# A change to a kernel

A Trainium2 kernel in raw Bass for eight cores. Each change is traced through the code before it is run; then its result is given, and at the end why.

## The inputs

From the reference program:

~~~python
D_MODEL = 1024
BATCH = 32
SEQ = 2048
DEPTH = 1
CHUNK = 64
EPS = 1e-6
D_FF = 4 * D_MODEL
SGU_BLOCK = 128
SGU_GROUPS = 8
SGU_WIDTH = D_MODEL
SGU_GDIM = SGU_WIDTH // SGU_GROUPS
SSM_INNER = 2 * D_MODEL
SSM_HEADDIM = 64
SSM_HEADS = SSM_INNER // SSM_HEADDIM
SSM_GROUPS = 8
SSM_HPG = SSM_HEADS // SSM_GROUPS
SSM_STATE = 128
SSM_CONV = 4
SSM_CONV_DIM = SSM_INNER + 2 * SSM_GROUPS * SSM_STATE
SSM_CHUNK = CHUNK
IN_WIDTHS = (SGU_WIDTH, SGU_WIDTH, SSM_INNER, SSM_CONV_DIM, SSM_HEADS, D_MODEL, D_MODEL)
IN_DIM = sum(IN_WIDTHS)
IN_SPLITS = [int(s) for s in np.cumsum(IN_WIDTHS)[:-1]]
kernel_name = "hybrid_gmlp_ssd_macaron_block"
def setup_inputs(seed: int = 0) -> dict:
    key = jax.random.key(seed)
    ks = jax.random.split(key, 24)
    f32 = jnp.float32
    nrm = lambda k, shape, s: jax.random.normal(k, shape, f32) * s
    gain = lambda k, shape: 1.0 + 0.02 * jax.random.normal(k, shape, f32)
    dt = jnp.exp(jax.random.uniform(ks[13], (DEPTH, SSM_HEADS), f32, np.log(1e-3), np.log(1e-1)))
    return {
        "x": jax.random.normal(ks[0], (BATCH, SEQ, D_MODEL), f32),
        "ffn1_norm": gain(ks[1], (DEPTH, D_MODEL)),
        "ffn1_w_in": nrm(ks[2], (DEPTH, D_MODEL, 2 * D_FF), D_MODEL ** -0.5),
        "ffn1_w_out": nrm(ks[3], (DEPTH, D_FF, D_MODEL), D_FF ** -0.5),
        "mix_norm": gain(ks[4], (DEPTH, D_MODEL)),
        "w_in": nrm(ks[5], (DEPTH, D_MODEL, IN_DIM), D_MODEL ** -0.5),
        "sgu_ln_g": gain(ks[6], (DEPTH, SGU_WIDTH)),
        "sgu_ln_b": nrm(ks[7], (DEPTH, SGU_WIDTH), 0.02),
        "sgu_w_s": nrm(ks[8], (DEPTH, SGU_GROUPS, SGU_BLOCK, SGU_BLOCK), SGU_BLOCK ** -0.5),
        "sgu_b_s": gain(ks[9], (DEPTH, SGU_GROUPS, SGU_BLOCK)),
        "conv_w": nrm(ks[10], (DEPTH, SSM_CONV, SSM_CONV_DIM), SSM_CONV ** -0.5),
        "conv_b": nrm(ks[11], (DEPTH, SSM_CONV_DIM), 0.02),
        "dt_bias": dt + jnp.log(-jnp.expm1(-dt)),
        "a_log": jnp.log(jax.random.uniform(ks[12], (DEPTH, SSM_HEADS), f32, 1.0, 16.0)),
        "d_skip": gain(ks[14], (DEPTH, SSM_HEADS)),
        "ssm_norm": gain(ks[15], (DEPTH, SSM_INNER)),
        "w_a": nrm(ks[16], (DEPTH, SGU_WIDTH, D_MODEL), SGU_WIDTH ** -0.5),
        "w_b": nrm(ks[17], (DEPTH, SSM_INNER, D_MODEL), SSM_INNER ** -0.5),
        "w_o": nrm(ks[18], (DEPTH, D_MODEL, D_MODEL), D_MODEL ** -0.5),
        "ffn2_norm": gain(ks[19], (DEPTH, D_MODEL)),
        "ffn2_w_in": nrm(ks[20], (DEPTH, D_MODEL, 2 * D_FF), D_MODEL ** -0.5),
        "ffn2_w_out": nrm(ks[21], (DEPTH, D_FF, D_MODEL), D_FF ** -0.5),
        "final_norm": gain(ks[22], (D_MODEL,)),
    }
~~~

## The kernel

This version passes the check below. Parts that the changes do not touch are left out, as marked.

~~~python
import collections
import numpy as np
import concourse.bass as bass
import concourse.mybir as mybir
F32 = mybir.dt.float32
BF16 = mybir.dt.bfloat16
AF = mybir.ActivationFunctionType
ALU = mybir.AluOpType
AX = mybir.AxisListType
PAGE = 256
_ESZ = {F32: 4, BF16: 2}
class Buf:
    __slots__ = ("last_w", "readers", "excl")
    def __init__(self, excl=False):
        self.last_w = None
        self.readers = []
        self.excl = excl
class Acc:
    __slots__ = ("ap", "bufs")
    def __init__(self, ap, bufs):
        self.ap = ap
        self.bufs = bufs
    def v(self, f):
        return Acc(f(self.ap), self.bufs)
    def bc(self, shape, axis):
        return Acc(self.ap.unsqueeze(axis).to_broadcast(shape), self.bufs)
    def n(self):
        return int(np.prod(self.ap.shape[1:]))
class Tn:
    def __init__(self, handle, space, off, shape, dtype, pages):
        self.t = handle
        self.space = space
        self.off = off
        self.shape = list(shape)
        self.dtype = dtype
        self.esz = _ESZ[dtype]
        self.pages = pages
        st = []
        s = 1
        for d in reversed(self.shape[1:]):
            st.append(s)
            s *= d
        self.strides = list(reversed(st))
# ... lines 44 to 69 left out
        for jj in range(j - 1, -1, -1):
# ... lines 71 to 81 left out
        bufs = []
# ... lines 83 to 94 left out
class Mem:
    def __init__(self, nc):
        self.nc = nc
        self.base = (nc.sbuf_base + 255) // 256 * 256
        self.top = nc.sbuf_top
        self.cur = self.base
        self.sb_pages = {}
        self.ps_pages = {}
        self.n = 0
        self.ps = nc.alloc_psum_tensor("psall", [128, 4096], F32)
    def at(self, name, shape, dtype, off):
        self.n += 1
        size = int(np.prod(shape[1:])) * _ESZ[dtype]
        assert self.base + off + size <= self.top, (name, off, size, self.top - self.base)
        h = self.nc.alloc_sbuf_tensor_at("%s_%d" % (name, self.n), list(shape), dtype, offset=self.base + off)
        return Tn(h, "sb", self.base + off, shape, dtype, self.sb_pages)
    def alloc(self, name, shape, dtype):
        size = int(np.prod(shape[1:])) * _ESZ[dtype]
        off = self.cur - self.base
        self.cur += (size + 255) // 256 * 256
        assert self.cur <= self.top, ("SBUF overflow", name, self.cur - self.base, self.top - self.base)
        return self.at(name, shape, dtype, off)
    def used(self):
        return self.cur - self.base
    def psum(self, bank, nbanks=1, dtype=F32, shape=None):
        ap = self.ps[:, bank * 512:(bank + nbanks) * 512]
        n = nbanks * 512
        if dtype != F32:
            ap = ap.bitcast(dtype)
            n = n * 4 // _ESZ[dtype]
        return PsView(ap, bank, nbanks, dtype, n, self.ps_pages, shape)
class PsView:
    def __init__(self, ap, bank, nbanks, dtype, n, pages, shape):
        self.ap0 = ap
        self.bufs = []
        for b in range(bank, bank + nbanks):
            if b not in pages:
                pages[b] = Buf(excl=True)
            self.bufs.append(pages[b])
        if shape is not None:
            names = " ".join("d%d" % i for i in range(len(shape)))
            kw = {"d%d" % i: s for i, s in enumerate(shape)}
            self.ap0 = ap.rearrange("p (%s) -> p %s" % (names, names), **kw)
    def __getitem__(self, idx):
        return Acc(self.ap0[idx], self.bufs)
class DramBuf:
    def __init__(self):
        self.buf = Buf()
    def acc(self, ap):
        return Acc(ap, [self.buf])
_ACT_SETS = {
# ... lines 146 to 150 left out
HOP = 0.15
TABLE = 1.3
class Op:
    __slots__ = ("eng", "fn", "reads", "writes", "dma", "cost", "func", "deps", "sem_key", "sig", "sig_val", "start", "end")
    def __init__(self, eng, fn, reads, writes, cost, dma=None, func=None):
        self.eng = eng
        self.fn = fn
        self.reads = reads
        self.writes = writes
        self.dma = dma
        self.cost = cost
        self.func = func
        self.deps = ()
        self.sem_key = None
        self.sig = False
        self.sig_val = 0
        self.start = 0.0
        self.end = 0.0
class Task:
    __slots__ = ("gen", "prio", "head", "hold", "banks", "bias")
    def __init__(self, gen, prio, bias=0.0):
        self.gen = gen
        self.bias = bias
        self.prio = prio if isinstance(prio, tuple) else (prio, prio)
        self.head = None
        self.hold = None
        self.banks = 0
class Banks:
    def __init__(self, free):
        self.free = list(free)
        self.queue = []
    def give(self, b):
        self.free.append(b)
class Sched:
    ENGS = ("pe", "act", "dve", "pool", "sp")
    def __init__(self, banks):
        self.streams = {e: [] for e in self.ENGS}
        self.efree = {e: 0.0 for e in self.ENGS}
        self.pipe = 0.0
        self.table = "silu"
        self.banks = banks
        self.tasks = []
# ... lines 193 to 238 left out
    def serves(self, func):
        for k in ("silu", "gelu", "exp", "lnexp"):
            if func in _ACT_SETS[k]:
                return k
        raise KeyError(func)
    def ready(self, ops):
        eng = ops[0].eng
        t = self.efree[eng]
        for op in ops:
            for d in self.deps_of(op):
                e = d.end + (HOP if d.eng != eng or d.dma is not None else 0.0)
                if e > t:
                    t = e
        f = ops[0].func
        if f is not None and f not in _ACT_SETS[self.table]:
            t += TABLE
        return t
    def spawn(self, gen, prio, bias=0.0):
        t = Task(gen, prio, bias)
        self.tasks.append(t)
        self.advance(t, None)
# ... lines 260 to 266 left out
        t.banks = 0
# ... lines 268 to 276 left out
    def run(self):
        while self.tasks:
# ... lines 279 to 297 left out
            if best is None:
                assert not self.tasks, "the tasks wait for each other"
                break
            t = best[1]
# ... lines 302 to 304 left out
    def emit(self, nc):
# ... lines 306 to 320 left out
        for k in sorted(cnt):
            sems[k] = nc.alloc_semaphore(name="s_%s_%s" % k)
        with nc.Block() as block:
            def run(e):
                def body(eng):
                    waited = {}
                    for op in self.streams[e]:
# ... lines 328 to 338 left out
                        if op.sig:
                            bi.then_inc(sems[op.sem_key], 16 if op.dma is not None else 1)
                return body
            block.tensor(run("pe"))
# ... lines 343 to 346 left out
def _dve(n, rate=1):
    return (n / rate + 151) / 960
def _actc(n, ptrs=0):
    return 0.18 + n * 0.000833 + 0.09 * ptrs
def _poolc(n):
    return 0.12 + n * 0.00205
def mm(out, lhsT, rhs, start, stop):
    n = rhs.n()
    cost = (max(n, 150) * (4 if rhs.ap.dtype == F32 else 1) / 2400) + 0.003
    return Op("pe", lambda e: e.matmul(out.ap, lhsT=lhsT.ap, rhs=rhs.ap, start=start, stop=stop), [lhsT, rhs], [out], cost)
def transpose(out, in_, ident):
    return Op("pe", lambda e: e.transpose(out.ap, in_.ap, ident.ap), [in_, ident], [out], 0.13 if in_.ap.dtype == F32 else 0.066)
def act(out, in_, func, scale=1.0, bias=None, accum=None):
    reads, writes, kw, ptrs = [in_], [out], {}, 0
    if isinstance(scale, Acc):
        reads.append(scale)
        kw["scale"] = scale.ap
        ptrs += 1
    elif scale != 1.0:
        kw["scale"] = scale
    if isinstance(bias, Acc):
        reads.append(bias)
        kw["bias"] = bias.ap
        ptrs += 1
    elif bias is not None:
        kw["bias"] = bias
    if accum is not None:
        writes.append(accum)
        kw["accum_out"] = accum.ap
        ptrs += 1
    return Op("act", lambda e: e.activation(out=out.ap, in_=in_.ap, func=func, **kw), reads, writes, _actc(in_.n(), ptrs), func=func.name)
def tt(eng, out, a, b, op, rate=1):
    c = (0.62 if op == ALU.pow else 0) + _poolc(out.n()) if eng == "pool" else _dve(out.n(), rate)
    return Op(eng, lambda e: e.tensor_tensor(out=out.ap, in0=a.ap, in1=b.ap, op=op), [a, b], [out], c)
def stt(out, a, s, b, op0, op1):
    reads = [a, b]
    sc = s
    if isinstance(s, Acc):
        reads.append(s)
        sc = s.ap
    return Op("dve", lambda e: e.scalar_tensor_tensor(out=out.ap, in0=a.ap, scalar=sc, in1=b.ap, op0=op0, op1=op1), reads, [out],
              _dve(out.n()) + 0.05)
def tsc(out, a, s1, op0, s2=None, op1=None, rate=1):
    reads = [a]
    v1, v2 = s1, s2
    if isinstance(s1, Acc):
        reads.append(s1)
        v1 = s1.ap
    if isinstance(s2, Acc):
        reads.append(s2)
        v2 = s2.ap
    kw = {} if op1 is None else {"op1": op1}
    return Op("dve", lambda e: e.tensor_scalar(out=out.ap, in0=a.ap, scalar1=v1, scalar2=v2, op0=op0, **kw), reads, [out], _dve(out.n(), rate) + 0.05)
def copy(eng, out, in_, rate=1):
    if eng == "act":
        return act(out, in_, AF.Copy)
    return Op(eng, lambda e: e.tensor_copy(out.ap, in_.ap), [in_], [out], _dve(out.n(), rate))
def dma(out, in_, key, nbytes, eng="sp"):
    return Op(eng, lambda e: e.dma_start(out=out.ap, in_=in_.ap), [in_], [out], nbytes / 300e3, dma=key)
D = 1024
KC = 8
TT = 512
NBLK = 4
FF = 4096
EPS = 1e-6
UNIT = 4096
C_U, C_V, C_Z, C_X, C_DT, C_GA, C_GB = 0, 1024, 2048, 4096, 8192, 8224, 9248
C_B, C_C = C_X + 2048, C_X + 3072
P_FFN1, P_MIX, P_FFN2, P_FIN, P_CW, P_CB, P_SSMG, P_LNG, P_LNB = 0, 8, 16, 24, 32, 160, 192, 208, 216
NCPP = 224
B_DTB, B_ALOG, B_DSK, B_BS, B_FIN = 0, 32, 64, 96, 96 + 1024
NBCS = B_FIN + 1024
W_SHAPES = {"ffn1_w_in": (D, 2 * FF), "ffn1_w_out": (FF, D), "w_in": (D, 10272), "w_a": (D, D), "w_b": (2 * D, D),
            "w_o": (D, D), "ffn2_w_in": (D, 2 * FF), "ffn2_w_out": (FF, D)}
def ffn_units(p):
    out = []
    for half in range(2):
        for i in range(8):
            c = 2048 * half + 256 * i
            out.append(((p + "_w_in", 0, 8, c, 256), (p + "_w_in", 0, 8, FF + c, 256)))
        for hf in range(2):
            for u2 in range(2):
                out.append(((p + "_w_out", 16 * half + 8 * u2, 8, 512 * hf, 512),))
    return out
def mix_units():
    out = [(("w_in", 0, 8, C_DT, 32),)]
    for q in range(4):
        out.append((("w_in", 0, 8, C_X + 512 * q, 512),))
        out.append((("w_in", 0, 8, C_B + 256 * q, 256), ("w_in", 0, 8, C_C + 256 * q, 256)))
    for c in (C_U, C_V):
        out += [(("w_in", 0, 8, c + 512 * i, 512),) for i in range(2)]
    out += [(("w_a", 0, 8, 512 * i, 512),) for i in range(2)]
    out += [(("w_b", 0, 8, 256 * i, 256), ("w_b", 8, 8, 256 * i, 256)) for i in range(4)]
    out += [(("w_o", 0, 8, 512 * i, 512),) for i in range(2)]
    return out
def gate_units():
    return [(("w_in", 0, 8, c + 512 * i, 512),) for c, k in ((C_Z, 4), (C_GA, 2), (C_GB, 2)) for i in range(k)]
def build_nc(n_seq, seq_len):
    ntok = n_seq * seq_len
    tps = seq_len // TT
    ntiles = n_seq * tps
    nc = bass.Bass("TRN2", target_bir_lowering=False)
    x_d = nc.dram_tensor("x", [ntok, D], F32, kind="ExternalInput").ap()
    out_d = nc.dram_tensor("out", [ntok, D], F32, kind="ExternalOutput").ap()
    W = {k: nc.dram_tensor(k, list(s), F32, kind="ExternalInput").ap() for k, s in W_SHAPES.items()}
    cpp_d = nc.dram_tensor("cpp", [128, NCPP], F32, kind="ExternalInput").ap()
    bcs_d = nc.dram_tensor("bcs", [128, NBCS], F32, kind="ExternalInput").ap()
    wst_d = nc.dram_tensor("wst", [128, 8, 128], F32, kind="ExternalInput").ap()
    U1, U2, UM, UG = ffn_units("ffn1"), ffn_units("ffn2"), mix_units(), gate_units()
    units = U1 + U2 + UM + UG
    place = {u: i for i, u in enumerate(units)}
    wscr = nc.dram_tensor("wscr", [len(units), 128, UNIT], BF16).ap()
    h1_d = nc.dram_tensor("h1scr", [ntok, D], F32).ap()
    h2_d = nc.dram_tensor("h2scr", [ntok, D], F32).ap()
    wscr_b = [DramBuf() for _ in units]
    def blocks():
        return [[DramBuf() for _ in range(NBLK)] for _ in range(ntiles)]
    x_b, h1_b, h2_b, out_b = blocks(), blocks(), blocks(), blocks()
    def rows(d, bufs, t, b):
        r = t * TT + 128 * b
        return bufs[t][b].acc(d[r:r + 128, :])
    M = Mem(nc)
    S = Sched(Banks([4, 5, 6, 7]))
# ... lines 470 to 482 left out
    hcb = M.alloc("hcb", [128, 32, 3], F32)
    stats = [M.alloc("stats%d" % i, [128, 8], F32) for i in range(6)]
    nF = M.alloc("nF", [128, 8, 512], BF16)
    nM = M.alloc("nM", [128, 8, 512], BF16)
    actb = M.alloc("actb", [128, 16, 512], BF16)
    ringF_t = [M.alloc("ringF%d" % i, [128, UNIT], BF16) for i in range(3)]
    ringM_t = [M.alloc("ringM%d" % i, [128, UNIT], BF16) for i in range(2)]
    ringG_t = [M.alloc("ringG", [128, UNIT], BF16)]
    sg = [M.alloc("sg%d" % i, [128, 512], F32) for i in range(2)]
    hF = [M.alloc("hF%d" % i, [128, D], F32) for i in range(4)]
    xinF = [M.alloc("xinF%d" % i, [128, D], F32) for i in range(2)]
    xinM = [M.alloc("xinM%d" % i, [128, D], F32) for i in range(1)]
    fsq = M.alloc("fsq", [128, D], BF16)
    Sst = M.alloc("Sst", [128, 2048], F32)
    S_bf = [M.alloc("S_bf%d" % i, [128, 512], BF16) for i in range(2)]
    ygT = M.alloc("ygT", [128, 16, 512], BF16)
    w0 = M.used()
    xs = [M.alloc("xs%d" % i, [128, 4, 512], BF16) for i in range(2)]
    BT = [M.alloc("BT%d" % i, [128, 2, 512], BF16) for i in range(2)]
    CT = [M.alloc("CT%d" % i, [128, 2, 512], BF16) for i in range(2)]
# ... lines 503 to 506 left out
    EM = [M.alloc("EM%d" % i, [128, 8, 128], BF16) for i in range(2)]
    t1 = [M.alloc("t1_%d" % i, [128, 512], F32) for i in range(2)]
    w1 = M.used()
    cbm = M.alloc("cbm", [128, 2, 128], BF16)
    zs = [M.alloc("zs%d" % i, [128, 512], BF16) for i in range(2)]
    td = M.alloc("td", [128, 512], F32)
    yg = M.alloc("yg", [128, 512], BF16)
    acc = [M.alloc("acc%d" % i, [128, 512], F32) for i in range(2)]
    hct = M.at("hct", [128, 32, 3], F32, acc[0].off - M.base)
    xo = M.alloc("xo", [128, 2, 512], BF16)
    sm = M.alloc("sm", [128, 7, 128], F32)
    ugl = M.at("ugl", [128, 8, 512], BF16, w0)
    v_ln = M.at("v_ln", [128, 4, D], BF16, w0 + 8192)
    tb = M.at("tb", [128, 8, 512], F32, w0)
    hM = [M.at("hM%d" % i, [128, D], F32, w0 + 4096 * i) for i in range(4)]
    o = w0 + 16384
    vg = [M.at("vg%d" % i, [128, D], F32, o + 4096 * i) for i in range(4)]
    merged = M.at("merged", [128, 8, 512], BF16, o)
    sgt = [M.at("sgt%d" % i, [128, 512], F32, o + 8192 + 2048 * i) for i in range(2)]
    ftmp = M.at("ftmp", [128, 4, 128], F32, o + 12288)
    gtmp = M.at("gtmp", [128, 512], F32, o + 14336)
    bst = M.at("bst", [128, 4, 2, 6], F32, o + 16384)
    bmv = M.at("bmv", [128, 4, 4], F32, o + 16640)
    assert o + 16896 <= w1, (o + 16896, w1)
    init_a = M.at("init_a", [128, 8, 128], F32, w0)
    init_b = M.at("init_b", [128, 8, 128], F32, w0 + 4096)
    ones_b = M.at("ones_b", [128, 128], BF16, w0 + 8192)
    tk = collections.defaultdict(int)
    def psum(b, dtype=F32, shape=None):
        return M.psum(b, 1, dtype, shape)
    class Ring:
        def __init__(self, name, bufs, seq):
            self.name, self.bufs, self.todo, self.seq = name, bufs, seq, []
            self.loaded = self.taken = 0
            self.freed = set(range(-len(bufs), 0))
            self.kept = set()
        def load(self):
            n = len(self.bufs)
            for u in self.todo:
                if u is None:
                    yield can_pick
                    pick()
                    continue
                k = len(self.seq)
                self.seq.append(u)
                slot = k % n
                yield lambda k=k: k - n in self.freed and (k < n or k - n in self.kept)
                ui = place[u]
                dst = self.bufs[slot]
                size = sum(p[2] * p[4] for p in u)
                if tk["w", ui] == 0:
                    tk["w", ui] = 1
                    at = 0
                    for pi, (w, k0, kn, c0, cols) in enumerate(u):
                        d = dst[:, at:at + kn * cols].v(lambda a, kn=kn: a.rearrange("p (k n) -> p k n", k=kn))
                        s = Acc(W[w][128 * k0:128 * (k0 + kn), c0:c0 + cols].rearrange("(k p) n -> p k n", p=128), [])
                        yield dma(d, s, "c%s%d_%d" % (self.name, slot, pi), kn * cols * 128 * 6, "pool")
                        at += kn * cols
                    self.loaded = k + 1
                    S.spawn(self.keep(k, ui, slot, size), 3)
                else:
                    self.kept.add(k)
                    yield dma(dst[:, 0:size], wscr_b[ui].acc(wscr[ui, :, 0:size]), "l%s%d" % (self.name, slot), size * 256)
                    self.loaded = k + 1
        def keep(self, k, ui, slot, size):
            yield dma(wscr_b[ui].acc(wscr[ui, :, 0:size]), self.bufs[slot][:, 0:size], "k%s%d" % (self.name, slot), size * 256)
            self.kept.add(k)
        def take(self):
            k = self.taken
            self.taken += 1
            yield lambda: self.loaded > k
            return View(self.bufs[k % len(self.bufs)], self.seq[k], k)
        def release(self, u):
            self.freed.add(u.k)
    class View:
        def __init__(self, t, u, k):
            self.t = t
            self.k = k
            self.at = []
            o = 0
            for p in u:
                self.at.append((o, p[4]))
                o += p[2] * p[4]
        def sl(self, part, kc, a, b):
            o, cols = self.at[part]
            o += kc * cols
            return self.t[:, o + a:o + b]
    seq = []
    count = {1: 0, 2: 0}
    def can_pick():
        return count[1] < ntiles or tk["wo"] > count[2]
    def pick():
        ahead = count[1] - tk["wo"]
        kind = 1 if count[1] < ntiles and (ahead < 2 or tk["wo"] <= count[2]) else 2
        seq.append((kind, count[kind]))
        count[kind] += 1
    def ffn_stream():
        for f in range(2 * ntiles):
            yield None
            yield from (U1 if seq[f][0] == 1 else U2)
    ringF = Ring("f", ringF_t, ffn_stream())
    ringM = Ring("m", ringM_t, UM * ntiles)
    ringG = Ring("g", ringG_t, UG * ntiles)
    def setup():
        yield dma(cpp[:], Acc(cpp_d, []), "c0", 1000)
        yield dma(bcs[:], Acc(bcs_d[:, 0:96], []), "c1", 1000)
        yield dma(gfin[:], Acc(bcs_d[:, B_FIN:B_FIN + D], []), "c2", 1000)
        yield dma(init_a[:], Acc(bcs_d[:, B_BS:B_BS + 1024].rearrange("p (g t) -> p g t", g=8), []), "c3", 1000)
        yield dma(init_b[:], Acc(wst_d, []), "c4", 1000)
        for dst, val in ((ones_f, 1.0), (ones_b, 1.0), (mhalf, -0.5)):
            yield Op("pool", lambda e, dst=dst, val=val: e.memset(dst[:].ap, val), [], [dst[:]], 0.2)
        for dst, pat, cm, cmp in ((tri_b, 1, -1, ALU.is_ge), (tri_f, 1, -1, ALU.is_ge), (strict_b, -1, 1, ALU.is_gt), (ident_b, 1, -1, ALU.is_equal), (ident_f, 1, -1, ALU.is_equal)):
            yield Op("pool", lambda e, dst=dst, pat=pat, cm=cm, cmp=cmp: e.affine_select(
                out=dst[:].ap, in_=ones_f[:].ap, pattern=[[pat, 128]], compare_op=cmp, fill=0.0, base=0, channel_multiplier=cm),
                [ones_f[:]], [dst[:]], 0.3)
        al = bcs[:, B_ALOG:B_ALOG + 32]
        yield act(al, al, AF.Exp)
        yield tsc(al, al, -1.0, ALU.mult)
        yield copy("dve", WsT[:], init_b[:])
        yield Op("dve", lambda e: e.memset(WsT[64:128, :, 0:64].ap, 0.0), [], [WsT[:]], 0.5)
        for hh in range(2):
            b, = yield 1
            ps = psum(b, F32, [4, 128])
            yield mm(ps[:], ones_b[:], WsT[:, 4 * hh:4 * hh + 4, :], True, True)
            for g4 in range(4):
                g = 4 * hh + g4
                yield stt(Kc[:, g, :], ps[:, g4, :], cpp[:, P_LNB + g:P_LNB + g + 1], init_a[:, g, :], ALU.mult, ALU.add)
            S.banks.give(b)
        tk["setup"] = 1
    def rms(src, st):
        yield act(fsq[:], src, AF.Square, accum=st[:, 0:1])
        yield tsc(st[:, 1:2], st[:, 0:1], 1.0 / D, ALU.mult, EPS, ALU.add)
        yield tt("pool", st[:, 2:3], st[:, 1:2], mhalf[:, 0:1], ALU.pow)
    def norm_a(name, total, known, job, xin, st):
        k = 0
        n = len(xin)
        for i in range(total):
            yield lambda: known(i)
            srcs, ready = job(i)
            for b in range(NBLK):
                x = xin[k % n]
                yield lambda b=b: ready(b) and tk[name + "b"] > k - n
                yield dma(x[:], srcs[b], "x%s%d" % (name, k % n), 524288)
                yield from rms(x[:], st)
                yield tsc(x[:], x[:], st[:, 2:3], ALU.mult, rate=2)
                k += 1
                tk[name + "a"] = k
    def norm_b(name, total, gain_of, free, xin, dst):
        k = 0
        for i in range(total):
            yield lambda: free(i) and tk[name + "a"] > k
            gain = gain_of(i)
            for b in range(NBLK):
                yield lambda: tk[name + "a"] > k
                for hh in range(2):
                    bk, = yield 1
                    ps = psum(bk, F32, [4, 128])
                    yield [transpose(ps[:, c, :], xin[k % len(xin)][:, 512 * hh + 128 * c:512 * hh + 128 * c + 128], ident_f[:]) for c in range(4)]
                    g0 = gain + 4 * hh
                    yield tt("dve", dst[:, 4 * hh:4 * hh + 4, 128 * b:128 * b + 128], ps[:], cpp[:, g0:g0 + 4].bc([128, 4, 128], 2), ALU.mult)
                    S.banks.give(bk)
                k += 1
                tk[name + "b"] = k
            tk[name] = i + 1
    def hf_load():
        for f in range(2 * ntiles):
            yield lambda: len(seq) > f
            kind, t = seq[f]
            for b in range(NBLK):
                yield lambda: (f == 0 or tk["hst", f - 1, b] > 0) and (kind == 1 or tk["h2", t] > b)
                yield dma(hF[b][:], rows(x_d, x_b, t, b) if kind == 1 else rows(h2_d, h2_b, t, b), "hl%d" % b, 524288)
                tk["hl", f] += 1
    def h1_store(f, t, b):
        yield dma(rows(h1_d, h1_b, t, b), hF[b][:], "hs%d" % b, 524288)
        tk["h1", t] += 1
        tk["hst", f, b] = 1
    fin_free = [1]
    def finish(f, t, b):
        st = stats[2 + b % 2]
        h = hF[b]
        yield lambda: tk["fin"] >= 4 * t + b
        yield from rms(h[:], st)
        yield stt(h[:], h[:], st[:, 2:3], gfin[:], ALU.mult, ALU.mult)
        tk["fin"] = 4 * t + b + 1
        yield dma(rows(out_d, out_b, t, b), h[:], "oo%d" % b, 524288)
        tk["hst", f, b] = 1
    def ffn():
        rot = 0
        for f in range(2 * ntiles):
            yield lambda: tk["nF"] > f
            kind, t = seq[f]
            for half in range(2):
                for i in range(8):
                    u = yield from ringF.take()
                    for jj in range(2):
                        j = 2 * i + jj
                        pg, pu = psum(rot), psum(rot + 1)
                        rot = (rot + 2) % 4
                        for part, ps in enumerate((pg, pu)):
                            yield [mm(ps[:], u.sl(part, kc, 128 * jj, 128 * jj + 128), nF[:, kc, :], kc == 0, kc == KC - 1) for kc in range(KC)]
                        s_ = sg[j % 2][:]
                        yield act(s_, pg[:], AF.Silu)
                        yield tt("dve", actb[:, j, :], pu[:], s_, ALU.mult)
                    ringF.release(u)
                if half == 1:
                    tk["nFfree"] = f + 1
                for hf in range(2):
                    cols = slice(512 * hf, 512 * hf + 512)
                    for u2 in range(2):
                        u = yield from ringF.take()
                        for b in range(NBLK):
                            ps = psum(b)
                            yield [mm(ps[:], actb[:, 8 * u2 + kc, 128 * b:128 * b + 128], u.sl(0, kc, 0, 512), u2 == 0 and kc == 0, u2 == 1 and kc == KC - 1)
                                   for kc in range(KC)]
                            if u2 == 1:
                                if half == 0 and hf == 0:
                                    yield lambda b=b: tk["hl", f] > b
                                yield stt(hF[b][:, cols], ps[:], 0.5, hF[b][:, cols], ALU.mult, ALU.add)
                                if half == 1 and hf == 1:
                                    if kind == 1:
                                        S.spawn(h1_store(f, t, b), 1)
                                    else:
                                        S.spawn(finish(f, t, b), 1)
                        ringF.release(u)
                rot = 0
    def conv():
        k = 0
        cw3 = cpp[:, P_CW:P_CW + 128].v(lambda a: a.rearrange("p (j q) -> p j q", q=4))
        for t in range(ntiles):
            yield lambda: tk["nM"] > t and tk["S3"] >= 16 * t and tk["mt"] >= 2 * t
            if t % tps == 0:
                yield Op("pool", lambda e: e.memset(halo[:].ap, 0.0), [], [halo[:]], 0.2)
            for kk in (0, 1, 2):
                w_ = 3 - kk
                d = hcb[:, :, 0:w_] if kk == 0 else hct[:, :, 0:w_]
                yield tt("dve", d, halo[:, :, kk:3], cw3.v(lambda a: a[:, :, kk:kk + 1].to_broadcast([128, 32, w_])), ALU.mult)
                if kk:
                    yield tt("dve", hcb[:, :, 0:w_], hcb[:, :, 0:w_], hct[:, :, 0:w_], ALU.add)
            u = yield from ringM.take()
            bk, = yield 1
            pd = psum(bk)
            for b in range(NBLK):
                yield [mm(pd[:, 32 * b:32 * b + 32], nM[:, kc, 128 * b:128 * b + 128], u.sl(0, kc, 0, 32), kc == 0, kc == KC - 1) for kc in range(KC)]
            ringM.release(u)
            def s(i):
                return sm[:, i, :]
            def s3(i):
                return sm[:, i, :].v(lambda a: a.rearrange("p (b k) -> p b k", b=4))
            yield tt("dve", s3(0), pd[:, 0:128].v(lambda a: a.rearrange("p (b k) -> p b k", b=4)), bcs[:, B_DTB:B_DTB + 32].bc([128, 4, 32], 1), ALU.add)
            S.banks.give(bk)
            yield stt(s(1), s(0), -1.0, s(0), ALU.mult, ALU.max)
            yield act(s(2), s(1), AF.Exp, scale=-1.0)
            yield act(s(1), s(2), AF.Ln, bias=1.0)
            yield stt(s(3), s(0), 0.0, s(1), ALU.max, ALU.add)
            yield tt("dve", s3(4), s3(3), bcs[:, B_ALOG:B_ALOG + 32].bc([128, 4, 32], 1), ALU.mult)
            bk, = yield 1
            pc = psum(bk)
            yield [mm(pc[:, 0:128], tri_f[:], s(4), True, True), mm(pc[:, 128:256], ones_f[:], s(4), True, True)]
            yield act(sm[:, 5:7, :], pc[:, 0:256].v(lambda a: a.rearrange("p (i k) -> p i k", i=2)), AF.Exp)
            yield copy("dve", s(0), pc[:, 0:128])
            yield tt("dve", s(1), pc[:, 128:256], s(0), ALU.subtract)
            S.banks.give(bk)
            yield act(s(2), s(1), AF.Exp)
            tk["dt"] = t + 1
            for q in range(4):
                for un in range(2):
                    u = yield from ringM.take()
                    for c in range(4):
                        cc = 4 * q + c if un == 0 else (16 + 2 * q + c if c < 2 else 24 + 2 * q + c - 2)
                        bk, = yield 1
                        ps = psum(bk)
                        part, c0 = (0, 128 * c) if un == 0 else (c // 2, 128 * (c % 2))
                        yield [mm(ps[:], u.sl(part, kc, c0, c0 + 128), nM[:, kc, :], kc == 0, kc == KC - 1) for kc in range(KC)]
                        yield lambda: tk["P2"] >= k - 1
                        a_ = acc[k % 2]
                        yield act(a_[:], ps[:], AF.Identity, scale=cpp[:, P_CW + 4 * cc + 3:P_CW + 4 * cc + 4], bias=cpp[:, P_CB + cc:P_CB + cc + 1])
                        yield act(halo[:, cc, :], ps[:, 509:512], AF.Copy)
                        for kk in (2, 1, 0):
                            sh = 3 - kk
                            yield stt(a_[:, sh:512], ps[:, 0:512 - sh], cpp[:, P_CW + 4 * cc + kk:P_CW + 4 * cc + kk + 1], a_[:, sh:512], ALU.mult, ALU.add)
                        S.banks.give(bk)
                        yield tt("dve", a_[:, 0:3], a_[:, 0:3], hcb[:, cc, :], ALU.add)
                        k += 1
                        tk["P1"] = k
                    ringM.release(u)
    def spread():
        k = 0
        for Q in range(4 * ntiles):
            p = Q % 2
            yield lambda: tk["S3"] >= 4 * (Q - 1) and tk["T"] >= Q // 4
            for c in range(8):
                yield lambda: tk["P1"] > k
                if c < 4:
                    d = xo[:, c % 2, :]
                elif c < 6:
                    d = BT[p][:, c - 4, :]
                else:
                    d = CT[p][:, c - 6, :]
                yield act(d, acc[k % 2][:], AF.Silu)
                k += 1
                tk["P2"] = k
                if c in (1, 3, 5):
                    bk, = yield 1
                    ps = psum(bk, BF16, [4, 2, 128])
                    src = BT[p] if c == 5 else xo
                    yield [transpose(ps[:, b, c2, :], src[:, c2, 128 * b:128 * b + 128], ident_b[:]) for c2 in range(2) for b in range(NBLK)]
                    d = Btok[p][:] if c == 5 else xs[p][:, :, 128 * (c - 1):128 * (c - 1) + 256]
                    yield copy("act" if c == 1 else "dve", d, psum(bk, BF16, [4, 256])[:], 2)
                    S.banks.give(bk)
            tk["PQ"] = Q + 1
    def k8(a):
        return a.v(lambda x: x.rearrange("p (k j) -> p k j", k=8))
# ... lines 819 to 842 left out
    def state():
        for i in range(16 * ntiles):
            Q, b = divmod(i, 4)
            t, q, p, pq = Q // 4, Q % 4, i % 2, Q % 2
            blk = slice(128 * b, 128 * b + 128)
            h0 = 32 * b + 8 * q
            yield lambda: tk["S1"] > i and tk["S3"] >= i - 1
            if i % (16 * tps) == 0:
                yield Op("pool", lambda e: e.memset(Sst[:].ap, 0.0), [], [Sst[:]], 1.8)
            sq = Sst[:, 512 * q:512 * q + 512]
            yield act(S_bf[p][:], sq, AF.Copy)
            bk, = yield 1
            ps = psum(bk)
            yield [mm(ps[:, 256 * g:256 * g + 256], Btok[pq][:, b, 128 * g:128 * g + 128], xd[p][:, 256 * g:256 * g + 256], True, True) for g in range(2)]
            yield tt("dve", k8(sq), k8(sq), sm[:, 6, h0:h0 + 8].bc([128, 8, 64], 2), ALU.mult)
            yield tt("dve", sq, ps[:], sq, ALU.add)
            S.banks.give(bk)
            b2 = yield 2
            po, pd = psum(b2[0]), psum(b2[1])
            yield [mm(po[:, 256 * g:256 * g + 256], CT[pq][:, g, blk], S_bf[p][:, 256 * g:256 * g + 256], True, True) for g in range(2)]
            yield [mm(pd[:, 64 * k:64 * k + 64], EM[p][:, k, :], xdt[p][:, 64 * k:64 * k + 64], True, True) for k in range(8)]
            yield tt("dve", k8(t1[p][:]), k8(po[:]), sm[:, 5, h0:h0 + 8].bc([128, 8, 64], 2), ALU.mult)
            yield tt("dve", t1[p][:], pd[:], t1[p][:], ALU.add)
            for bb in b2:
                S.banks.give(bb)
            tk["S2"] = i + 1
    def gated():
        for i in range(16 * ntiles):
            Q, b = divmod(i, 4)
            q, p, pq = Q % 4, i % 2, Q % 2
            blk = slice(128 * b, 128 * b + 128)
            yield lambda: tk["PQ"] > Q
            if b == 0:
                u = yield from ringG.take()
            bk, = yield 1
            ps = psum(bk)
            yield [mm(ps[:], nM[:, kc, blk], u.sl(0, kc, 0, 512), kc == 0, kc == KC - 1) for kc in range(KC)]
            if b == 3:
                ringG.release(u)
            yield act(zs[p][:], ps[:], AF.Silu)
            S.banks.give(bk)
            yield tt("pool", k8(td[:]), k8(xs[pq][:, b, :]), bcs[:, B_DSK + 8 * q:B_DSK + 8 * q + 8].bc([128, 8, 64], 2), ALU.mult)
            yield lambda: tk["S2"] > i
            y = t1[p]
            yield tt("dve", y[:], y[:], td[:], ALU.add)
            yield tt("dve", y[:], y[:], zs[p][:], ALU.mult)
            st = stats[4 + p]
            for g in range(2):
                yield act(fsq[:, 0:256], y[:, 256 * g:256 * g + 256], AF.Square, accum=st[:, g:g + 1])
            yield tsc(st[:, 2:4], st[:, 0:2], 1.0 / 256, ALU.mult, EPS, ALU.add)
            yield tt("pool", st[:, 4:6], st[:, 2:4], mhalf[:, 0:2], ALU.pow)
            for g in range(2):
                yield tsc(yg[:, 256 * g:256 * g + 256], y[:, 256 * g:256 * g + 256], st[:, 4 + g:5 + g], ALU.mult, rate=2)
            bk, = yield 1
            ps = psum(bk, BF16, [8, 128])
            yield [transpose(ps[:, c, :], yg[:, 128 * c:128 * c + 128], ident_b[:]) for c in range(4)]
            yield tt("dve", ygT[:, 4 * q:4 * q + 4, blk], ps[:, 0:4, :], cpp[:, P_SSMG + 4 * q:P_SSMG + 4 * q + 4].bc([128, 4, 128], 2), ALU.mult)
            S.banks.give(bk)
            tk["S3"] = i + 1
    def tail():
        for t in range(ntiles):
# ... lines 904 to 932 left out
            for g in range(8):
# ... lines 934 to 936 left out
                yield stt(ftmp[:], ps[:], cpp[:, P_LNG + g:P_LNG + g + 1], Kc[:, g, :].bc([128, 4, 128], 1), ALU.mult, ALU.add)
                S.banks.give(bk)
                ug = ugl[:, g, :]
                yield tt("pool", ug, ug, ftmp[:].v(lambda a: a.rearrange("p b t -> p (b t)")), ALU.mult)
            for m in range(8):
                if m % 4 == 0:
                    ug = yield from ringG.take()
                    uw = yield from ringM.take()
                c0 = 128 * (m % 4)
                bk, = yield 1
                ps = psum(bk)
                yield [mm(ps[:], ug.sl(0, kc, c0, c0 + 128), nM[:, kc, :], kc == 0, kc == KC - 1) for kc in range(KC)]
                s_ = sgt[m % 2][:]
                yield act(s_, ps[:], AF.Tanh, scale=0.5)
                S.banks.give(bk)
                bk, = yield 1
                ps = psum(bk)
                yield [mm(ps[:], uw.sl(0, kc, c0, c0 + 128), ugl[:, kc, :], kc == 0, kc == KC - 1) for kc in range(KC)]
                yield stt(merged[:, m, :], s_, 1.0, ps[:], ALU.add, ALU.mult)
                S.banks.give(bk)
                if m % 4 == 3:
                    ringG.release(ug)
                    ringM.release(uw)
            for m in range(8):
                if m % 4 == 0:
                    ug = yield from ringG.take()
                c0 = 128 * (m % 4)
                bk, = yield 1
                ps = psum(bk)
                yield [mm(ps[:], ug.sl(0, kc, c0, c0 + 128), nM[:, kc, :], kc == 0, kc == KC - 1) for kc in range(KC)]
                yield act(tb[:, m, :], ps[:], AF.Tanh, scale=0.5)
                S.banks.give(bk)
                if m % 4 == 3:
                    ringG.release(ug)
            tk["nMfree"] = t + 1
            for m in range(8):
                if m % 2 == 0:
                    uw = yield from ringM.take()
                c0 = 128 * (m % 2)
                bk, = yield 1
                ps = psum(bk)
                for pt in range(2):
                    yield [mm(ps[:], uw.sl(pt, kc, c0, c0 + 128), ygT[:, 8 * pt + kc, :], pt == 0 and kc == 0, pt == 1 and kc == KC - 1) for kc in range(KC)]
                yield stt(gtmp[:], tb[:, m, :], 1.0, ps[:], ALU.add, ALU.mult)
                S.banks.give(bk)
                yield tt("pool", merged[:, m, :], merged[:, m, :], gtmp[:], ALU.add)
                if m % 2 == 1:
                    ringM.release(uw)
                    yield dma(hM[m // 2][:], rows(h1_d, h1_b, t, m // 2), "hm%d" % (m // 2), 524288)
            tk["wo"] = t + 1
            for hf in range(2):
                u = yield from ringM.take()
                tk["mt"] = 2 * t + hf + 1
                cols = slice(512 * hf, 512 * hf + 512)
                for b in range(NBLK):
                    bk, = yield 1
                    ps = psum(bk)
                    yield [mm(ps[:], merged[:, kc, 128 * b:128 * b + 128], u.sl(0, kc, 0, 512), kc == 0, kc == KC - 1) for kc in range(KC)]
                    yield stt(hM[b][:, cols], ps[:], 0.5, hM[b][:, cols], ALU.mult, ALU.add)
                    S.banks.give(bk)
                    if hf == 1:
                        yield dma(rows(h2_d, h2_b, t, b), hM[b][:], "ho%d" % b, 524288)
                        tk["h2", t] += 1
                ringM.release(u)
            tk["T"] = t + 1
    def start():
        yield from setup()
        S.spawn(ringF.load(), 2)
        S.spawn(ringM.load(), 2)
        S.spawn(ringG.load(), 2)
        def job_f(i):
            kind, t = seq[i]
            if kind == 1:
                return [rows(x_d, x_b, t, b) for b in range(NBLK)], lambda b: True
            return [rows(h2_d, h2_b, t, b) for b in range(NBLK)], lambda b: tk["h2", t] > b
        def job_m(t):
            return [rows(h1_d, h1_b, t, b) for b in range(NBLK)], lambda b: tk["h1", t] > b
        S.spawn(norm_a("nF", 2 * ntiles, lambda i: len(seq) > i, job_f, xinF, stats[0]), 4)
        S.spawn(norm_b("nF", 2 * ntiles, lambda i: P_FFN1 if seq[i][0] == 1 else P_FFN2, lambda i: tk["nFfree"] >= i, xinF, nF), 4)
        S.spawn(norm_a("nM", ntiles, lambda i: True, job_m, xinM, stats[1]), 4)
        S.spawn(norm_b("nM", ntiles, lambda i: P_MIX, lambda i: tk["nMfree"] >= i, xinM, nM), 4)
        S.spawn(hf_load(), 4)
        S.spawn(state(), 5)
        S.spawn(gated(), 6)
        S.spawn(front(), 7)
        S.spawn(tail(), 8)
        S.spawn(spread(), 9)
        S.spawn(conv(), 10)
        S.spawn(ffn(), (11, 0), 0.8)
    S.spawn(start(), 0)
    S.run()
    last = Op("sp", lambda e: e.nop(), [out_b[t][b].acc(out_d) for t in range(ntiles) for b in range(NBLK)], [], 0.1)
    S.commit(last)
    with nc.allow_low_precision("bf16 matmul operands, fp32 accumulation"):
        S.emit(nc)
    return nc, S
def prep_consts(inp):
    f = lambda a: np.ascontiguousarray(np.asarray(a, dtype=np.float32))
    fm = lambda v, nch: f(v).reshape(nch, 128).T
    cpp = np.zeros((128, NCPP), np.float32)
    cpp[:, P_FFN1:P_FFN1 + 8] = fm(inp["ffn1_norm"][0], 8)
    cpp[:, P_MIX:P_MIX + 8] = fm(inp["mix_norm"][0], 8)
    cpp[:, P_FFN2:P_FFN2 + 8] = fm(inp["ffn2_norm"][0], 8)
    cpp[:, P_FIN:P_FIN + 8] = fm(inp["final_norm"], 8)
    cw = f(inp["conv_w"][0])
# ... lines 1042 to 1054 left out
WMAP = {"ffn1_w_in": "ffn1_w_in", "ffn1_w_out": "ffn1_w_out", "w_in": "w_in", "w_a": "w_a", "w_b": "w_b", "w_o": "w_o",
        "ffn2_w_in": "ffn2_w_in", "ffn2_w_out": "ffn2_w_out"}
def make_in_maps(inp, n_cores, n_seq, seq_len):
    cpp, bcs, wst = prep_consts(inp)
    x = np.asarray(inp["x"], dtype=np.float32)
    shared = {k: np.ascontiguousarray(np.asarray(inp[v], dtype=np.float32)[0]) for k, v in WMAP.items()}
    shared.update(cpp=cpp, bcs=bcs, wst=wst)
    maps = []
    for c in range(n_cores):
        xs = np.ascontiguousarray(x[c * n_seq:(c + 1) * n_seq].reshape(n_seq * seq_len, D))
        d = dict(shared)
        d["x"] = xs
        maps.append(d)
    return maps
def kernel(**inputs):
    from concourse.bass_utils import run_bass_kernel_spmd
    x = np.asarray(inputs["x"])
    B, L, _ = x.shape
    n_cores = 8
    n_seq = B // n_cores
    nc, S = build_nc(n_seq, L)
    maps = make_in_maps(inputs, n_cores, n_seq, L)
    res = run_bass_kernel_spmd(nc, maps, core_ids=list(range(n_cores)))
    out = np.stack([r["out"].reshape(n_seq, L, D) for r in res.results], axis=0).reshape(B, L, D)
    return out.astype(np.float32)
~~~

## The check

Each version is built for the chip and then run in the instruction-level simulator with its race detector on. The run must end, and the outputs must be finite and agree with the reference within bounds. A version can fail by a data race, a semaphore race, a deadlock, NaN or inf, wrong values, a read of memory that it has not written, or a refusal by the build. The simulator fills memory that was never written with NaN and refuses most reads of bytes that still belong to an earlier tile. The race detector takes semaphore waits and drains, with what follows from them, as order. Queue order serves between TensorE's matmuls and transposes, except in the row-tile case below; on another engine it does not order a compute instruction's write after an earlier compute instruction's read, whatever the distance. It also counts as data races, when nothing orders them, two engines on one PSUM bank and 32-partition quadrant, reads included; two matmuls from different row tiles of one tiling mode into one bank and quadrant; and two Pool instructions in which different Q7 cores both read or both write the same 16 partitions, the cores being counted from each operand's start partition. A wait on an engine's compute instruction covers its earlier compute instructions. Most reads of SBUF or PSUM bytes last written under another tensor's name are refused, padding included.

## Change 1, to the kernel above

~~~diff
--- before.py
+++ after.py
@@ -528,6 +528,10 @@
     bst = M.at("bst", [128, 4, 2, 6], F32, o + 16384)
     bmv = M.at("bmv", [128, 4, 4], F32, o + 16640)
     assert o + 16896 <= w1, (o + 16896, w1)
+    tw_h = [M.at("tw_h%d" % i, [128, D], F32, w0 + 4096 * i) for i in range(4)]
+    tw_x = [M.at("tw_x%d" % i, [128, D], F32, w0 + 16384 + 4096 * i) for i in range(2)]
+    tw_sg = [M.at("tw_sg%d" % i, [128, 512], F32, w0 + 24576 + 2048 * i) for i in range(2)]
+    assert w0 + 28672 <= w1
     init_a = M.at("init_a", [128, 8, 128], F32, w0)
     init_b = M.at("init_b", [128, 8, 128], F32, w0 + 4096)
     ones_b = M.at("ones_b", [128, 128], BF16, w0 + 8192)
@@ -540,6 +544,7 @@
             self.loaded = self.taken = 0
             self.freed = set(range(-len(bufs), 0))
             self.kept = set()
+            self.shared = {}
         def load(self):
             n = len(self.bufs)
             for u in self.todo:
@@ -575,11 +580,19 @@
             k = self.taken
             self.taken += 1
             yield lambda: self.loaded > k
-            return View(self.bufs[k % len(self.bufs)], self.seq[k], k)
+            return View(self.bufs[k % len(self.bufs)], self.seq[k], k, 1)
+        def share(self, k):
+            yield lambda: self.loaded > k
+            if k not in self.shared:
+                self.shared[k] = View(self.bufs[k % len(self.bufs)], self.seq[k], k, 2)
+            return self.shared[k]
         def release(self, u):
-            self.freed.add(u.k)
+            u.users -= 1
+            if u.users == 0:
+                self.freed.add(u.k)
     class View:
-        def __init__(self, t, u, k):
+        def __init__(self, t, u, k, users):
+            self.users = users
             self.t = t
             self.k = k
             self.at = []
@@ -591,6 +604,8 @@
             o, cols = self.at[part]
             o += kc * cols
             return self.t[:, o + a:o + b]
+    pair = ntiles > 1
+    njobs = 2 * ntiles - pair
     seq = []
     count = {1: 0, 2: 0}
     def can_pick():
@@ -599,9 +614,9 @@
         ahead = count[1] - tk["wo"]
         kind = 1 if count[1] < ntiles and (ahead < 2 or tk["wo"] <= count[2]) else 2
         seq.append((kind, count[kind]))
-        count[kind] += 1
+        count[kind] += 2 if pair and len(seq) == 1 else 1
     def ffn_stream():
-        for f in range(2 * ntiles):
+        for f in range(njobs):
             yield None
             yield from (U1 if seq[f][0] == 1 else U2)
     ringF = Ring("f", ringF_t, ffn_stream())
@@ -669,7 +684,7 @@
                 tk[name + "b"] = k
             tk[name] = i + 1
     def hf_load():
-        for f in range(2 * ntiles):
+        for f in range(njobs):
             yield lambda: len(seq) > f
             kind, t = seq[f]
             for b in range(NBLK):
@@ -690,50 +705,73 @@
         tk["fin"] = 4 * t + b + 1
         yield dma(rows(out_d, out_b, t, b), h[:], "oo%d" % b, 524288)
         tk["hst", f, b] = 1
+    def ffn_job(take, n_, a_, h_, g_, bank, resid, freed, done):
+        rot = 0
+        for half in range(2):
+            for i in range(8):
+                u = yield from take()
+                for jj in range(2):
+                    j = 2 * i + jj
+                    pg, pu = psum(bank[rot]), psum(bank[rot + 1])
+                    rot = (rot + 2) % 4
+                    for part, ps in enumerate((pg, pu)):
+                        yield [mm(ps[:], u.sl(part, kc, 128 * jj, 128 * jj + 128), n_[:, kc, :], kc == 0, kc == KC - 1) for kc in range(KC)]
+                    s_ = g_[j % 2][:]
+                    yield act(s_, pg[:], AF.Silu)
+                    yield tt("dve", a_[:, j, :], pu[:], s_, ALU.mult)
+                ringF.release(u)
+            if half == 1:
+                freed()
+            for hf in range(2):
+                cols = slice(512 * hf, 512 * hf + 512)
+                for u2 in range(2):
+                    u = yield from take()
+                    for b in range(NBLK):
+                        ps = psum(bank[b])
+                        yield [mm(ps[:], a_[:, 8 * u2 + kc, 128 * b:128 * b + 128], u.sl(0, kc, 0, 512), u2 == 0 and kc == 0, u2 == 1 and kc == KC - 1)
+                               for kc in range(KC)]
+                        if u2 == 1:
+                            if half == 0 and hf == 0:
+                                yield lambda b=b: resid(b)
+                            yield stt(h_[b][:, cols], ps[:], 0.5, h_[b][:, cols], ALU.mult, ALU.add)
+                            if half == 1 and hf == 1:
+                                done(b)
+                    ringF.release(u)
+            rot = 0
     def ffn():
-        rot = 0
-        for f in range(2 * ntiles):
+        for f in range(njobs):
             yield lambda: tk["nF"] > f
             kind, t = seq[f]
-            for half in range(2):
-                for i in range(8):
-                    u = yield from ringF.take()
-                    for jj in range(2):
-                        j = 2 * i + jj
-                        pg, pu = psum(rot), psum(rot + 1)
-                        rot = (rot + 2) % 4
-                        for part, ps in enumerate((pg, pu)):
-                            yield [mm(ps[:], u.sl(part, kc, 128 * jj, 128 * jj + 128), nF[:, kc, :], kc == 0, kc == KC - 1) for kc in range(KC)]
-                        s_ = sg[j % 2][:]
-                        yield act(s_, pg[:], AF.Silu)
-                        yield tt("dve", actb[:, j, :], pu[:], s_, ALU.mult)
-                    ringF.release(u)
-                if half == 1:
-                    tk["nFfree"] = f + 1
-                for hf in range(2):
-                    cols = slice(512 * hf, 512 * hf + 512)
-                    for u2 in range(2):
-                        u = yield from ringF.take()
-                        for b in range(NBLK):
-                            ps = psum(b)
-                            yield [mm(ps[:], actb[:, 8 * u2 + kc, 128 * b:128 * b + 128], u.sl(0, kc, 0, 512), u2 == 0 and kc == 0, u2 == 1 and kc == KC - 1)
-                                   for kc in range(KC)]
-                            if u2 == 1:
-                                if half == 0 and hf == 0:
-                                    yield lambda b=b: tk["hl", f] > b
-                                yield stt(hF[b][:, cols], ps[:], 0.5, hF[b][:, cols], ALU.mult, ALU.add)
-                                if half == 1 and hf == 1:
-                                    if kind == 1:
-                                        S.spawn(h1_store(f, t, b), 1)
-                                    else:
-                                        S.spawn(finish(f, t, b), 1)
-                        ringF.release(u)
-                rot = 0
+            def freed():
+                tk["nFfree"] = f + 1
+            def done(b):
+                S.spawn(h1_store(f, t, b) if kind == 1 else finish(f, t, b), 1)
+            at = iter(range(len(U1)))
+            take = (lambda: ringF.share(next(at))) if pair and f == 0 else ringF.take
+            yield from ffn_job(take, nF, actb, hF, sg, (0, 1, 2, 3), lambda b: tk["hl", f] > b, freed, done)
+            if pair and f == 0:
+                ringF.taken = len(U1)
+    def twin_store(b):
+        yield dma(rows(h1_d, h1_b, 1, b), tw_h[b][:], "hs%d" % b, 524288)
+        tk["h1", 1] += 1
+    def twin():
+        for b in range(NBLK):
+            yield dma(tw_h[b][:], rows(x_d, x_b, 1, b), "ht%d" % b, 524288)
+        yield lambda: tk["nF"] > 0 and tk["nT"] > 0
+        bank = yield 4
+        def freed():
+            tk["twinfree"] = 1
+        def done(b):
+            S.banks.give(bank[b])
+            S.spawn(twin_store(b), 1)
+            tk["twin"] += 1
+        at = iter(range(len(U1)))
+        yield from ffn_job(lambda: ringF.share(next(at)), nM, ygT, tw_h, tw_sg, bank, lambda b: True, freed, done)
     def conv():
         k = 0
         cw3 = cpp[:, P_CW:P_CW + 128].v(lambda a: a.rearrange("p (j q) -> p j q", q=4))
         for t in range(ntiles):
-            yield lambda: tk["nM"] > t and tk["S3"] >= 16 * t and tk["mt"] >= 2 * t
+            yield lambda: tk["nM"] > t and tk["twin"] == NBLK and tk["S3"] >= 16 * t and tk["mt"] >= 2 * t
             if t % tps == 0:
                 yield Op("pool", lambda e: e.memset(halo[:].ap, 0.0), [], [halo[:]], 0.2)
             for kk in (0, 1, 2):
@@ -1011,10 +1049,16 @@
             return [rows(h2_d, h2_b, t, b) for b in range(NBLK)], lambda b: tk["h2", t] > b
         def job_m(t):
             return [rows(h1_d, h1_b, t, b) for b in range(NBLK)], lambda b: tk["h1", t] > b
-        S.spawn(norm_a("nF", 2 * ntiles, lambda i: len(seq) > i, job_f, xinF, stats[0]), 4)
-        S.spawn(norm_b("nF", 2 * ntiles, lambda i: P_FFN1 if seq[i][0] == 1 else P_FFN2, lambda i: tk["nFfree"] >= i, xinF, nF), 4)
+        S.spawn(norm_a("nF", njobs, lambda i: len(seq) > i, job_f, xinF, stats[0]), 4)
+        S.spawn(norm_b("nF", njobs, lambda i: P_FFN1 if seq[i][0] == 1 else P_FFN2, lambda i: tk["nFfree"] >= i, xinF, nF), 4)
         S.spawn(norm_a("nM", ntiles, lambda i: True, job_m, xinM, stats[1]), 4)
-        S.spawn(norm_b("nM", ntiles, lambda i: P_MIX, lambda i: tk["nMfree"] >= i, xinM, nM), 4)
+        S.spawn(norm_b("nM", ntiles, lambda i: P_MIX, lambda i: tk["nMfree"] >= i and (i > 0 or tk["twinfree"]), xinM, nM), 4)
+        if pair:
+            S.spawn(norm_a("nT", 1, lambda i: True, lambda i: ([rows(x_d, x_b, 1, b) for b in range(NBLK)], lambda b: True), tw_x, stats[4]), 4)
+            S.spawn(norm_b("nT", 1, lambda i: P_FFN1, lambda i: True, tw_x, nM), 4)
+            S.spawn(twin(), (12, 1), 0.8)
+        else:
+            tk["twinfree"], tk["twin"] = 1, NBLK
         S.spawn(hf_load(), 4)
         S.spawn(state(), 5)
         S.spawn(gated(), 6)
~~~

### Trace

1. Hunks in order.
 - New names `tw_h` (w0..w0+16384), `tw_x` (..24576) and `tw_sg` (..28672).
 - Ring gains `shared` and `share`; `release` counts `users`; View takes `users`.
 - `pair`, `njobs` = 31 for 16 tiles; the first pick advances `count[1]` by 2.
 - `hf_load` and `ffn_stream` run `njobs` jobs.
 - `ffn` becomes `ffn_job` plus `ffn`; new `twin` and `twin_store` (DMA keys `ht%d`, `hs%d`), using nM, ygT and four pool banks.
 - `conv` also waits for `tk["twin"] == NBLK`.
 - `start` spawns the nT norms (keys `xnT0/1`, stats[4]) and the twin; nM's norm waits for `twinfree`.

2. Job order. First pick: kind 1, tile 0, `count[1]` = 2. Second: `ahead` = 2, but `tk["wo"] <= count[2]` is 0 <= 0, so kind 1, tile 2. In all there are 15 kind-1 and 16 kind-2 jobs, which is 31. Tile 1 is the twin's, and `twin_store` writes its rows and raises `tk["h1", 1]`. No tile is lost.

3. Ring. Does a slot free too early? `share(k)` stores one View with 2 users, and `freed.add` runs only when both callers have released it. Trip 0 uses slot 0, trip 3 waits for `0 in freed` and `0 in kept`, and trip 23 uses slot 2. `ringF.taken` becomes 24 when main ends job 0, and job 1 takes k = 24. Each `next(at)` belongs to its own iterator. ringM and ringG take Views with one user. This holds.

4. Space and names. `o + 16896` = w0+33280 already fits below w1, so w0+28672 does too. Each new name is written before it is read: `tw_h` by DMA, `tw_x` by norm_a's DMA, `tw_sg` by the Silu. `init_a`, `init_b` and `ones_b` lie under `tw_h`, but `yield from setup()` finishes before the twin is spawned, and all tensors share `sb_pages`, which is kept by address. The exact page lookup is left out.

5. Can xs overwrite `tw_h` before the stores? `done(b)` raises `tk["twin"]` after only spawning the store. xs[0] is first written after two conv channels, which follow the dt matmuls and the nM norm of tile 0. The store has priority 1 and needs only the finished stt. The selection code is left out, but nothing printed puts the xs write first; if the store is committed first, the address record makes xs wait for it.

6. nM, ygT, stats. The twin reads nM until its last half-1 input group; `freed()` runs after those groups have been handed over, and norm_b for nM tile 0 needs `tk["twinfree"]`. ygT is next written by `gated`, behind `PQ`, behind `P1`, behind conv's new wait. `stats[4]` is used by `gated` only after that. All three close on these waits.

7. Banks and deadlock. `bank = yield 4` asks for all of 4..7, after nF and nT are done, when setup and those norms have given their banks back. While the twin holds them, norm_b for nF job 1 and nM tile 0 wait. The twin needs only main's ring progress; main in job 0 needs banks 0..3 and weights. No cycle. `done(b)` gives `bank[b]` after its stt. The two jobs never share a PSUM bank.

8. Operands. The twin's matmuls read BF16 SBUF and write F32 one-bank tiles; Silu reads PSUM and writes F32 SBUF; tt and stt each have one PSUM input. All match main's forms.

9. DMA semaphores. Keys `ht%d` and `xnT%d` are new. But `twin_store` uses `"hs%d" % b`, the key of `h1_store`. Can two DMAs on `hs0` be in flight? Earlier, successive `hs0` stores were separated by the buffer: the reload of hF[0] has to wait for the store that reads it, and the next store follows the reload. The twin's store reads `tw_h[0]` and writes another `h1_b` entry (tile 1), so it shares no Buf with `h1_store(0, 0, 0)`. Sources and destinations order nothing.

10. Could the sp queue order them through another wait? The load of hF[0] for job 1 (and nM's load of h1 tile 0, block 0) waits on `hs0` at 16. If either is queued before `twin_store(0)`, the first store is complete by then. Times in the last unit: a group is 8 matmuls of about 0.216 us, 1.7 us. After main's group its head is the stt, ready HOP = 0.15 later, while the twin's group can start at once. The store costs 524288/300e3 = 1.75 us by the model, and the Trainium skill gives about 2 us fixed per DMA besides. So the twin store can be queued before the hF[0] load. A lag of a whole unit (about 14 us) would put the load first. The lag is bounded by three slots and shrinks when main waits for weights: a unit's casts cost 10.5 us by the model and its keep 3.5 us, near the pair's 13.8 us on PE. A small lag is the likelier one.

11. Consequence. With both in flight, `hs0` receives 16 increments from each, and the wait at 16 for main's store can be met by a mixture. The Trainium skill states this for two DMAs sharing a semaphore: early engine completions of the second fill the count, so one semaphore is needed per in-flight slot. The same holds for b = 1..3. That is the semaphore race the check names. `commit` and `deps_of` are left out, so whether one key's DMAs are serialised there cannot be seen; no printed line does it, and every other key is bound to one buffer.

12. Remaining: `conv` for later tiles sees `twin` = 4 for good. `finish` still goes by `tk["fin"]` in tile order. Closures over `f`, `kind` and `t` are used within their own trip, and the spawned generators bind their arguments at the call.

13. Weighing. Values, banks, ring and names close on printed lines. The open fault is the shared `hs%d` key, reached when job 0's last unit stores both tiles. It depends on the lag between the jobs and on unseen key handling, so it is likely rather than certain. The forecast is a semaphore race, with a pass close behind if the commit code serialises a key.

Verdict before the run: it fails with a semaphore race (chance of passing: 45 in 100).

### Result

The version failed with a semaphore race.

~~~text
SemaphoreRace: SP (I-90458) waits for semaphore $128 s_dma_hs0 >= 16, which can be met by SP (I-90445) (incremented it to 16) and also by SP (I-90457) (incremented it to 32): on hardware the wait may pass after either.
~~~

## Trying a fix

Steps 9 to 11 found it. The message's semaphore s_dma_hs0 is counted to 16 by (I-90445) and to 32 by (I-90457), which are likely the stores of hF[0] and tw_h[0]; SP (I-90458) waits for 16. The key "hs%d" in twin_store needs its own name, as "ht%d" has.

~~~diff
--- before.py
+++ after.py
@@ -753,5 +753,5 @@
                 ringF.taken = len(U1)
     def twin_store(b):
-        yield dma(rows(h1_d, h1_b, 1, b), tw_h[b][:], "hs%d" % b, 524288)
+        yield dma(rows(h1_d, h1_b, 1, b), tw_h[b][:], "hu%d" % b, 524288)
         tk["h1", 1] += 1
     def twin():
~~~

Each "hu%d" semaphore now counts one DMA, so no second store can meet a wait on it, and "hs%d" again counts only stores of hF[b], separated by its reload. Four semaphores are added, and the message shows number $128. Every other new key is bound to one buffer. The rest of the change closed in the trace; the remaining risk is a fault in the twin's values or pages that the race hid. Chance of passing: 87 in 100.

The patched version passed the check.

The pass confirms that the shared key was the fault and that nothing it hid fails the check; the patched version was not run on a chip. The patch is a cure: the twin's stores keep their place and overlap, and each `hu%d` semaphore counts a single store. It gives up four more semaphores and no part of the change. That the two increments are the stores of `hF[0]` and `tw_h[0]` is a reading through left-out lines, which the try marks as likely. The printed lines show no other key bound to two buffers.

## Why change 1 failed

The deciding rule is the Trainium skill's, from its DMA page: with two DMAs in flight on one semaphore, early engine completions of the second can fill the first's count. Before the change, successive stores on one `hs%d` key both read the same `hF[b]`, and the reload between them had to wait for the first. A run on a chip could be harmed: the wait could pass before the first store has fully landed.

The trace in hindsight. Steps 9 and 11 hold and decide the case. The recounted figures hold as well: 31 jobs, 24 units, about 1.73 us a group, 1.75 us a store, 13.8 us for the pair on PE.

The result settles step 10's doubt: no earlier wait on `hs0` separated the two increments. It also settles step 11's: nothing unseen serialises one key's DMAs. The failing run reported `hs0` only; b = 1..3 rest on the same line, and the patched version renames the key for all four.

Step 4 left the page lookup open, step 5 the selection code, step 10 rested on modelled times, and step 11 on the unseen `commit` and `deps_of`. No second fault showed in the patched version.

To carry over. When a change adds a second producer that reuses an existing DMA semaphore key, look at each wait that counts the one transfer and not the other. The uncounted transfer has to be ordered after that wait, or after the increments that the wait counts. A buffer dependency or another wait can give that order. A new staging buffer removes the order that the old buffer gave.
